# A change to a kernel

A Trainium2 kernel in raw Bass. Each change is traced through the code before it is run; then its result is given, and at the end why.

## The inputs

From the reference program:

~~~python
D_MODEL = 1024
BATCH = 1
SEQ = 256
DEPTH = 1
N_META = 16
HEAD_DIM = 64
ATTN_HEADS = (D_MODEL // 2) // HEAD_DIM
KV_HEADS = 2
GQA_GROUP = ATTN_HEADS // KV_HEADS
ATTN_WIDTH = ATTN_HEADS * HEAD_DIM
KV_WIDTH = KV_HEADS * HEAD_DIM
LRU_WIDTH = D_MODEL // 2
LRU_BLOCKS = 8
LRU_BLOCK = LRU_WIDTH // LRU_BLOCKS
LRU_C = 8.0
CONV_WIDTH = 4
WINDOW = 128
BLOCK = 128
PAD = BLOCK - N_META
MIX_WIDTH = ATTN_WIDTH + LRU_WIDTH
IN_WIDTH = ATTN_WIDTH + 2 * KV_WIDTH + 2 * LRU_WIDTH
D_FF = 4 * D_MODEL
EPS = 1e-6
NEG = -1e30
HEAD_DIM_2 = 128
N_HEADS_MOBA = 8
N_HEADS_GDN = 8
MOBA_WIDTH = N_HEADS_MOBA * HEAD_DIM_2
GDN_WIDTH = N_HEADS_GDN * HEAD_DIM_2
MOBA_BLOCK = 256
MOBA_TOPK = 3
MOBA_Q_CHUNK = 32
GDN_CHUNK = 64
ROPE_THETA = 10000.0
D_FF_2 = -(-8 * D_MODEL // (3 * 256)) * 256
PLE_DIM = 256
IN_SIZES = (MOBA_WIDTH, MOBA_WIDTH, MOBA_WIDTH, 3 * GDN_WIDTH, GDN_WIDTH,
            N_HEADS_GDN, N_HEADS_GDN, D_MODEL, D_MODEL)
IN_WIDTH_2 = int(sum(IN_SIZES))
def setup_inputs(seed=0):
    out = dict(first_inputs(seed))
    for name, value in second_inputs(seed + 1).items():
        if name != "x":
            out[name + "_2"] = value
    return out
def setup_inputs(seed=0):
    import zlib
    import numpy as np
    out = dict(_drawn_inputs(seed))
    spreads = {}
    factors = {'b_a': 30.738, 'b_x': 8.0, 'attn_sinks': 8.0}
    for name, (base, spread) in spreads.items():
        noise = np.random.default_rng([zlib.crc32(name.encode()), seed]).standard_normal(out[name].shape)
        drawn = base * np.exp(spread * noise) if base else spread * noise
        out[name] = __import__('jax').numpy.asarray(drawn.astype(out[name].dtype))
    for name, factor in factors.items():
        out[name] = (out[name] * factor).astype(out[name].dtype)
    return out
~~~

## The kernel

This version passes the check below. Parts that the changes do not touch are left out, as marked.

~~~python
from contextlib import ExitStack
import numpy as np
import concourse.bass as bass
from concourse import mybir
F32 = mybir.dt.float32
F32R = mybir.dt.float32r
ALU = mybir.AluOpType
ACT = mybir.ActivationFunctionType
AX = mybir.AxisListType.X
P = 128
D = 1024
KC = D // P
S = 256
META = 16
T1 = S + META
NT = S // P
EPS = 1e-6
NEG = -1e30
QH, KVH, HD1 = 8, 2, 64
WINDOW = 128
LRU = 512
LT = LRU // P
# ... lines 23 to 28 left out
REGION = 16128
SC1 = HD1 ** -0.5
# ... lines 31 to 35 left out
def constant_table():
# ... lines 37 to 42 left out
    for n in range(LEVELS):
        b = 1 << n
        low = (r // (2 * b) == k // (2 * b)) & (r % (2 * b) >= b) & (k % (2 * b) < b)
        at = C_LEV + n * P
# ... lines 47 to 85 left out
    n, before = [0, 0], []
# ... lines 87 to 99 left out
EMPTIED = bank_counts()
# ... lines 101 to 111 left out
        self.eng, self.sem, self.n, self.links = eng, sem, 0, 0
# ... lines 113 to 117 left out
    def link(self, ins):
        self.mark(ins)
        self.wait()
# ... lines 121 to 138 left out
def build(nc, A):
    ctx = ExitStack()
    with ctx:
        def sb(name, shape, dt=F32):
            return ctx.enter_context(nc.sbuf_tensor(name, shape, dt))
        def sem(name):
            return ctx.enter_context(nc.semaphore(name))
        ps = ctx.enter_context(nc.psum_tensor("ps", [P, 8, 512], F32))
        acc, fm, ma, mb = ps[:, 0:4, :], ps[:, 4:6, :], ps[:, 6, :], ps[:, 7, :]
# ... lines 148 to 152 left out
        xTh = sb("xTh", [P, KC, T1], F32R)
        xTl = sb("xTl", [P, KC, T1], F32R)
        yTh = sb("yTh", [P, KC, S], F32R)
        yTl = sb("yTl", [P, KC, S], F32R)
# ... lines 157 to 162 left out
        st = sb("st", [P, 32])
        nst = sb("nst", [P, 16])
        R = sb("R", [P, REGION])
        def carve(state, *shape):
            n = int(np.prod(shape))
            a = R[:, state[0]:state[0] + n]
            state[0] += n
            assert state[0] <= REGION, state
            if len(shape) == 2:
                return a.rearrange("p (a b) -> p a b", a=shape[0])
            if len(shape) == 3:
                return a.rearrange("p (a b c) -> p a b c", a=shape[0], b=shape[1])
            return a
        c1 = [0]
        u = carve(c1, NT, D)
        meta = carve(c1, D)
        xr_pad = carve(c1, LT, T1 + 3)
# ... lines 180 to 188 stand in the diff
        v1 = carve(c1, 3, P)
        wa_bd = carve(c1, LT, P)
        wx_bd = carve(c1, LT, P)
# ... lines 192 to 199 stand in the diff
        hid_t = carve(cf, 2, S)
        hid_q = carve(cf, 2, S)
        hid_h = y2[:, 0:4 * S].rearrange("p (a b c) -> p a b c", a=2, b=2)
        hid_l = y2[:, 4 * S:8 * S].rearrange("p (a b c) -> p a b c", a=2, b=2)
        c2 = [NT * D]
        ybh = y2[:, 0:KC * S].rearrange("p (k n) -> p k n", k=KC)
# ... lines 206 to 219 left out
        zr = carve(c2, NT, S)
# ... lines 221 to 266 left out
        ident = cst[:, C_IDENT:C_TRI]
# ... lines 268 to 270 left out
        emptied = [sem("fm0_emptied"), sem("fm1_emptied")]
# ... lines 272 to 275 left out
        win_loaded, vec_ps, vec_out = sem("window_masks_loaded"), sem("vectors_in_psum"), sem("vectors_ready")
# ... lines 277 to 280 left out
        act_chain, dve_chain, pool_chain = sem("act_chain"), sem("dve_chain"), sem("pool_chain")
        rows_done = sem("half_rows_done")
        stat = sem("norm_root_ready")
        u_ready = sem("u_ready")
        ut_ps = sem("uT_in_psum")
        ut_hi, ut_lo = sem("uT_hi_ready"), sem("uT_lo_ready")
# ... lines 287 to 299 stand in the diff
        ab_hi, ab_ps, ab_out, ab_act, g_ready, gc_ps, gc_act, gc_ready = (
            sem(n) for n in ("ab_w_hi", "ab_in_psum", "ab_ready", "ab_act", "g_ready", "gc_in_psum", "gc_exp", "gc_ready"))
        ab_lo = sem("ab_w_lo")
        rot_out, rope_out, s2_ps, s2_max, s2_exp, s2_p, p2T_ps, p2T_a, p2T_v, o2_ps, o2_hi, o2_lo = (
            sem(n) for n in ("rope_halves", "rope_ready", "moba_scores", "moba_max", "moba_exp", "moba_p", "moba_pT",
# ... lines 305 to 332 left out
        def _(sp):
# ... lines 334 to 350 left out
            for t in range(NT):
# ... lines 352 to 354 left out
            for n, name in enumerate(("conv_b", "b_a", "b_x", "lru_lambda")):
                sp.dma_start(vec_rows[4 + n:5 + n, :], A[name]).then_inc(small1, 16)
            load(P_Q, cols(w_in, 0, 2, 0))
            sp.dma_start(sink, A["attn_sinks"][0].partition_broadcast(P)).then_inc(small1, 16)
            load(P_Q + 1, cols(w_in, 0, 2, 1))
            sp.dma_start(cst[:, C_WIN0:C_COS], A["cst"][:, C_WIN0:C_COS]).then_inc(win_loaded, 16)
            for m in range(2):
# ... lines 362 to 368 stand in the diff
            for i in rounds(sp, 7):
                load(P_FF1 + 1, cols(w1, 0, 16, i * 2 + 1), 4, i)
                load(P_FF1 + 2, rows(w2, i * 2), 4, i)
                load(P_FF1 + 3, cols(w1, 0, 16, i * 2 + 2), 4, i)
                load(P_FF1 + 4, rows(w2, i * 2 + 1), 4, i)
# ... lines 374 to 376 left out
            for i in rounds(sp, PAIRS):
                for n, off in enumerate((IN2_Q, IN2_K, IN2_GA, IN2_V)):
                    load(P_MOBA + n, cols(w_in2, off, 4, i), 4, i)
            for i in rounds(sp, PAIRS):
                for n, off in enumerate((IN2_CONV, IN2_CONV + D, IN2_CONV + 2 * D, IN2_Z)):
# ... lines 382 to 384 left out
            for n, w in enumerate((A["w_proj_a_2"][0], A["w_proj_b_2"][0])):
# ... lines 386 to 405 left out
            sp.wait_ge(stored, 32 * NT)
# ... lines 407 to 409 left out
        def _(pool):
# ... lines 411 to 414 left out
            pool.memset(wa_bd[:, :, :], 0.0).then_inc(filled, 1)
            pool.memset(wx_bd[:, :, :], 0.0).then_inc(filled, 1)
# ... lines 417 to 446 left out
            def convolve(fu, stride, a, pair):
                if not (isinstance(pair, int) and pair == 0):
                    pool.wait_ge(cv_out, pair * 3)
                chp.link(pool.tensor_copy(cw.rearrange("p t (k j) -> p t k j", k=3),
                                          cw_all.rearrange("p t (k h) -> p t k h", k=3)[:, :, :, bass.ds(pair * 2, 2)]))
                for c in (1, 3, 5):
                    for b in range(2):
                        pool.wait_ge(emptied[b], along(AFTER[b], fu + c, stride, a))
                    if not (isinstance(pair, int) and pair == 0):
                        pool.wait_ge(silu_out, pair)
                    y = cvn[:, c - 1:c + 1, :]
                    for tap in range(4):
                        x = raw[:, c - 1:c + 1, tap:tap + S]
                        w = cw[:, tap, c - 1:c + 1].unsqueeze(2).to_broadcast([P, 2, S])
                        ins = pool.tensor_tensor(cvt if tap else y, x, w, ALU.mult)
                        if tap:
                            chp.link(ins)
                            ins = pool.tensor_tensor(y, y, cvt, ALU.add)
                        if tap < 3:
                            chp.link(ins)
                    ins.then_inc(cv_out, 1)
# ... lines 468 to 476 left out
        def _(act):
            ch = Chain(act, act_chain)
            def hi(pu, stride=0, i=0):
                p, j = pu // 2, pu % 2
                if p >= P_ALL:
                    return
                layout = PLAN[p][0]
                if not isinstance(i, int):
                    assert stride % (2 * UNITS) == 0 or stride == 12
                    assert PLAN[(pu + stride) // 2] == PLAN[p]
                if isinstance(i, int):
                    pu, i, stride = pu + stride * i, 0, 0
                    p, layout = pu // 2, PLAN[pu // 2][0]
                if j == 0:
                    act.wait_ge(w_loaded[SLOT[p]], along(LOADS, p, stride // 2, i))
                if pu >= UNITS or not isinstance(i, int):
                    act.wait_ge(unit_done, i * stride + (pu - UNITS + 1))
                act.activation(split_view(wh, pu % UNITS, layout), raw_unit(SLOT[p], j, layout), ACT.Copy).then_inc(w_hi, 1)
            def unit_wait(pu, stride=0, i=0):
                act.wait_ge(unit_done, i * stride + (pu + 1))
            def root(src, at):
                n = src.shape[0]
                ch.link(act.activation(junk[0:n, :], src, ACT.Square, accum_out=st[0:n, at:at + 1]))
                act.activation(st[0:n, at + 4:at + 5], st[0:n, at:at + 1], ACT.Sqrt, bias=eps[0:n, 0:1], scale=1.0 / D).then_inc(stat, 1)
            pieces = [1]
            def root_of(at):
                act.activation(nst[:, at + 3:at + 4], nst[:, at + 1:at + 2], ACT.Sqrt, bias=nst[:, at + 2:at + 3], scale=1.0 / D).then_inc(stat, 1)
# ... lines 504 to 527 left out
            act.dma_start(meta[0:META, :], A["meta_tokens"]).then_inc(meta_loaded, 16)
            act.dma_start(ident, A["cst"][:, C_IDENT:C_TRI]).then_inc(ident_loaded, 16)
# ... lines 530 to 541 left out
            act.activation(xTh[:, :, 0:META], ma[:, 0:KC * META].rearrange("p (k n) -> p k n", k=KC), ACT.Copy).then_inc(ut_hi, 1)
            for n in range(4):
                piece_hi(n, META)
            for n in range(2, 4):
                hi(n)
            unit_wait(0)
            for v in range(KVH):
                for half in range(2):
                    ins = act.activation(kT1[64 * half:64 * half + 64, v, :], fm[64 * v:64 * v + 64, 0, 0:T1], ACT.Copy)
            ins.then_inc(emptied[0], 1)
            hi(4)
            unit_wait(1)
            act.activation(v1[:, 0:2, :], ma[:, 0:256].rearrange("p (a b) -> p a b", a=2), ACT.Copy)
            act.activation(v1[0:META, 2, :], ma[0:META, 256:384], ACT.Copy).then_inc(v1_out, 1)
            hi(5)
            act.wait_ge(vec_out, 1)
            ch.link(act.activation(lam_t[:, 0, :], cwb[:, :, 7], ACT.Abs))
            act.activation(lam_t[:, 1, :], lam_t[:, 0, :], ACT.Exp, scale=-1.0).then_inc(lam_e, 1)
            act.wait_ge(filled, 4)
            for m in range(4):
# ... lines 562 to 624 stand in the diff
            hi(23)
            rows_root(0, 0)
            sums_root(0, 1, 21)
            piece_hi(0)
            piece_hi(1)
            rows_root(0, 1)
            hi(24)
            piece_hi(2)
            piece_hi(3)
            hi(25)
            def ffn1_hidden(fu, par, n0, stride=0, i=0):
                for j in range(2):
                    unit_wait(fu + j, stride, i)
                    act.activation(hid_t[:, j, :], fm[:, j, 0:S], ACT.Relu).then_inc(emptied[j], 1)
                    hi(fu + j + 4, stride, i)
# ... lines 640 to 665 left out
            act.activation(dt_row[:, 1, :], dt_row[:, 1, :], ACT.Exp).then_inc(ab_act, 1)
            act.wait_ge(ab_ps, 1)
            act.activation(junk[0:16, 0:S], ma[0:16, 0:S], ACT.Copy).then_inc(ab_sb, 1)
            def moba_unit(c, fu, stride, a, pair):
                unit_wait(fu, stride, a)
                if c < 4:
                    act.wait_ge(rope_out, pair) if not (isinstance(pair, int) and pair == 0) else None
                    act.activation(qk[:, c, :], fm[:, c % 2, 0:S], ACT.Copy).then_inc(emptied[c % 2], 1)
                elif c < 6:
                    if c == 4:
                        act.wait_ge(emptied[0], along(EMPTIED0, fu, stride, a))
                        act.wait_ge(emptied[1], along(EMPTIED1, fu, stride, a))
                        act.activation(rot[0:64, :, :], qk[64:128, :, :], ACT.Copy)
                        act.activation(rot[64:128, :, :], qk[0:64, :, :], ACT.Copy).then_inc(rot_out, 1)
                    act.activation(ga[:, bass.ds(pair * 2 + (c - 4), 1), :].rearrange("p a n -> p (a n)"),
                                   fm[:, c % 2, 0:S], ACT.Copy).then_inc(emptied[c % 2], 1)
                elif c == 7:
                    for t in range(NT):
                        act.activation(va[:, t, :], fm[:, t, 0:S], ACT.Copy).then_inc(emptied[t], 1)
                hi(fu + 4, stride, a)
            def gdn_unit(c, fu, stride, a, pair):
                unit_wait(fu, stride, a)
                later = not (isinstance(pair, int) and pair == 0)
                if c < 6:
                    if later:
                        act.wait_ge(cv_out, (pair - 1) * 3 + (c // 2 + 1))
                    act.activation(raw[:, c, 3:3 + S], fm[:, c % 2, 0:S], ACT.Copy).then_inc(emptied[c % 2], 1)
                elif c == 7:
                    if later:
                        act.wait_ge(sz_out, pair)
                    for t in range(NT):
                        act.activation(zr[:, t, :], fm[:, t, 0:S], ACT.Copy).then_inc(emptied[t], 1)
                hi(fu + 4, stride, a)
            def gateb_unit(c, fu, stride, a, pair):
                unit_wait(fu, stride, a)
                act.activation(gb_s[:, c, :], fm[:, c % 2, 0:S], ACT.Copy).then_inc(emptied[c % 2], 1)
                hi(fu + 4, stride, a)
            def moba_stage(s, a):
                if s == 2:
                    act.wait_ge(s2_max, a + 1)
                    for n, (lo_, hi_) in enumerate(((0, 256), (256, 384))):
                        for j in range(2):
                            ins = act.activation(p2[:, j, lo_:hi_], sm2[:, j, lo_:hi_], ACT.Exp,
                                                 bias=st[:, 16 + 2 * n + j:17 + 2 * n + j], accum_out=st[:, 8 + 2 * n + j:9 + 2 * n + j])
# ... lines 710 to 713 left out
                if s == 4:
                    act.wait_ge(o2_ps, a + 1)
                    act.activation(yTh[:, bass.ds(a * 2, 2), :], ma[:, :].rearrange("p (j n) -> p j n", j=2), ACT.Copy).then_inc(o2_hi, 1)
                    if isinstance(a, int) and a == PAIRS - 1:
                        decays(0)
            def start_inverse():
                act.activation(X_, ident.unsqueeze(1).to_broadcast([P, 4, P]), ACT.Copy).then_inc(inv_start, 1)
            def gdn_stage(s, a):
                if s == 0:
# ... lines 723 to 725 left out
                    for q in (1, 0):
                        act.activation(sq[:, q * 512:(q + 1) * 512], cv[:, 2 * q:2 * q + 2, :].rearrange("p a b -> p (a b)"),
                                       ACT.Square).then_inc(sq_out, 1)
                if s == 1:
                    act.preload_act_table_set("natural_log_exp_and_others")
                    for n, q in enumerate((1, 0)):
# ... lines 732 to 734 left out
                        act.activation(rq, rq, ACT.Exp, scale=-0.5).then_inc(rk_out, 1)
# ... lines 736 to 765 left out
                if s == 15:
                    act.wait_ge(emptied[0], along(EMPTIED0, 2 * P_GDN + 8, 8, a))
                    act.wait_ge(emptied[1], along(EMPTIED1, 2 * P_GDN + 8, 8, a))
# ... lines 769 to 784 left out
            def out_root(b):
# ... lines 786 to 790 left out
                act.activation(st[:, 4:8], st[:, 4:8], ACT.Exp, scale=-0.5).then_inc(og_out, 1)
            def out_hi(b):
                act.wait_ge(yT_ps, b + 1)
                dst = ybh[:, bass.ds(b * 2, 2), :].rearrange("p j (c n) -> p j c n", c=2)
                act.activation(dst, ma[:, :].rearrange("p (c j n) -> p j c n", c=2, j=2), ACT.Copy).then_inc(yb_hi, 1)
# ... lines 796 to 803 left out
            for c in range(8):
                moba_unit(c, M + c, 8, 0, 0)
                if c == 1:
                    act.wait_ge(ab_out, 1)
                    act.activation(g_all[:, 0, :, :], ma[:, 256:288].rearrange("p (t n) -> p t n", t=2)[:, :, 0:8], ACT.Sigmoid).then_inc(ab_act, 1)
# ... lines 809 to 814 left out
            act.activation(g_all[:, 3, :, :], gcs[:, 0], ACT.Exp).then_inc(gc_act, 1)
            act.wait_ge(gc_ready, 1)
            act.activation(g_all[:, 4, :, :], g_all[:, 6, :, :], ACT.Exp).then_inc(gc_act, 1)
# ... lines 818 to 826 left out
            act.activation(ga, ga, ACT.Sigmoid).then_inc(sig_a, 1)
            act.wait_ge(emptied[0], EMPTIED0[2 * P_PROJA])
            act.wait_ge(emptied[1], EMPTIED1[2 * P_PROJA])
            act.activation(gb_s, gb_s, ACT.Sigmoid).then_inc(sig_b, 1)
# ... lines 831 to 834 left out
            for q in range(2):
                act.wait_ge(mg_out, 4 * q + 4)
                act.activation(yTh[:, 4 * q:4 * q + 4, :], gb_s[:, 4 * q:4 * q + 4, :], ACT.Copy).then_inc(mg_hi, 1)
# ... lines 838 to 842 left out
            def ple_rows(t):
                unit_wait(2 * P_PLE + 1)
                act.activation(e_row[:, t, :], high[:, 2 * t:2 * t + 2, :].rearrange("p b n -> p (b n)"), ACT.Copy).then_inc(emptied[t], 1)
# ... lines 846 to 861 left out
            def silu_gate(fu, stride=0, i=0, k=0):
                for j in range(2):
                    unit_wait(fu + j, stride, i)
                    if k > 0:
                        act.wait_ge(swi_m, i * (stride // 3) + 2 * (k - 1) + j + 1)
                    act.activation(gate_s[:, j, :], fm[:, j, 0:S], ACT.Silu).then_inc(swi_a, 1)
# ... lines 868 to 886 left out
            act.activation(st[:, 20:22], st[:, 16:18], ACT.Sqrt, bias=eps[:, 0:1], scale=1.0 / D).then_inc(e_root, 1)
# ... lines 888 to 899 left out
            for n in range(2 * NT):
# ... lines 901 to 904 left out
                act.activation(u[:, n // 2, n % 2 * 512:n % 2 * 512 + 512], acc[:, n, :], ACT.Sigmoid).then_inc(fin_sig, 1)
        @block.vector
        def _(dve):
            ch = Chain(dve, dve_chain)
            link = ch.link
            TT, TS, STT = dve.tensor_tensor, dve.tensor_scalar, dve.scalar_tensor_tensor
            def lo(pu, stride=0, i=0):
                p, j = pu // 2, pu % 2
                if p >= P_ALL:
                    return
                if isinstance(i, int):
                    pu, i, stride = pu + stride * i, 0, 0
                    p = pu // 2
                layout = PLAN[p][0]
                dve.wait_ge(w_hi, i * stride + (pu + 1))
                TT(split_view(wl, pu % UNITS, layout), raw_unit(SLOT[p], j, layout),
                   split_view(wh, pu % UNITS, layout).bitcast(F32), ALU.subtract).then_inc(w_lo, 1)
# ... lines 922 to 936 left out
            def piece_lo(n, off=0):
# ... lines 938 to 940 left out
                TT(xTl[:, ks, off + t * P:off + (t + 1) * P], acc[:, n, :].rearrange("p (k n) -> p k n", n=P),
                   xTh[:, ks, off + t * P:off + (t + 1) * P].bitcast(F32), ALU.subtract).then_inc(ut_lo, 1)
            def add_rows(g, t):
# ... lines 944 to 946 left out
                for half in range(2):
# ... lines 948 to 954 left out
                    TT(h[:, t, cols_], h[:, t, cols_], u[:, t, cols_], ALU.add).then_inc(h_ready, 1)
            def norm_rows(g, t):
# ... lines 957 to 959 left out
                for half in range(2):
                    cols_ = slice(half * 512, half * 512 + 512)
                    STT(u[:, t, cols_], h[:, t, cols_], nst[:, 11 + 4 * t:12 + 4 * t], gain[:, (g + 1) % 2, cols_], ALU.mult, ALU.mult).then_inc(u_ready, 1)
# ... lines 963 to 965 left out
            STT(u[:, 0, :], h[:, 0, :], st[:, 4:5], gain[:, 0, :], ALU.mult, ALU.mult).then_inc(u_ready, 1)
            inverse(6, META)
            STT(meta[0:META, :], meta[0:META, :], st[0:META, 6:7], gain[0:META, 0, :], ALU.mult, ALU.mult).then_inc(u_ready, 1)
            inverse(5)
            STT(u[:, 1, :], h[:, 1, :], st[:, 5:6], gain[:, 0, :], ALU.mult, ALU.mult).then_inc(u_ready, 1)
# ... lines 971 to 975 left out
            for n in range(4):
                piece_lo(n, META)
            for n in range(2, 6):
                lo(n)
            dve.wait_ge(vec_ps, 1)
            dve.tensor_copy(cwb, mb[:, 0:8 * LT].rearrange("p (m n) -> p m n", m=LT)).then_inc(vec_out, 1)
            lo(6)
            dve.wait_ge(lam_e, 1)
            log1p(lam_t[:, 1, :], lam_t[:, 2, :], lam_t[:, 3, :], lam_t[:, 4, :])
            link(TS(lam_t[:, 5, :], cwb[:, :, 7], -1.0, 0.0, ALU.mult, ALU.max))
            link(TT(lam_t[:, 4, :], lam_t[:, 4, :], lam_t[:, 5, :], ALU.add))
            TS(lam_t[:, 6, :], lam_t[:, 4, :], 8.0, None, ALU.mult)
            TS(lam_t[:, 7, :], lam_t[:, 4, :], -8.0, None, ALU.mult).then_inc(sp_ready, 1)
            for n in range(7, 10):
                lo(n)
            def soft_scores(b):
                nk = (P + META, 2 * P)[b]
                mask = cst[:, (C_WIN0, C_WIN1)[b]:(C_WIN0, C_WIN1)[b] + nk]
                dve.wait_ge(s1_ps, b + 1)
# ... lines 995 to 1025 stand in the diff
                    dve.wait_ge(emptied[b], AFTER[b][7 + 2 * q])
                for m in (2 * q, 2 * q + 1):
                    ins = TS(xc[:, m, :], xr_pad[:, m, 0:T1], cwb[:, m, 0:1], cwb[:, m, 4:5], ALU.mult, ALU.add)
                link(ins)
                for tap in range(1, 4):
                    for m in (2 * q, 2 * q + 1):
                        ins = STT(xc[:, m, :], xr_pad[:, m, tap:tap + T1], cwb[:, m, tap:tap + 1], xc[:, m, :], ALU.mult, ALU.add)
                    if tap < 3:
                        link(ins)
# ... lines 1035 to 1074 stand in the diff
            add_rows(1, 1)
            piece_lo(0)
            piece_lo(1)
            norm_rows(1, 1)
            piece_lo(2)
            piece_lo(3)
            for n in range(23, 26):
                lo(n)
            def ffn1_hidden(fu, par, n0, stride=0, i=0):
                for j in range(2):
                    lo(fu + j + 4, stride, i)
                    dve.wait_ge(emptied[j], along(AFTER[j], fu + j, stride, i))
# ... lines 1087 to 1118 left out
            def rope(b):
# ... lines 1120 to 1124 left out
                TT(qr, qr, rot, ALU.add).then_inc(rope_out, 1)
            def moba_stage(s, a):
                if s == 1:
                    dve.wait_ge(s2_ps, a + 1)
                    mask = cst[:, C_MOBA:C_WIN0].unsqueeze(1).to_broadcast([P, 2, 384])
# ... lines 1130 to 1132 left out
                    TS(st[:, 16:20], st[:, 16:20], -1.0, None, ALU.mult).then_inc(s2_max, 1)
# ... lines 1134 to 1147 left out
                if s == 4:
                    dve.wait_ge(o2_hi, a + 1)
                    TT(yTl[:, bass.ds(a * 2, 2), :], ma[:, :].rearrange("p (j n) -> p j n", j=2),
                       yTh[:, bass.ds(a * 2, 2), :].bitcast(F32), ALU.subtract).then_inc(o2_lo, 1)
# ... lines 1152 to 1160 left out
            def gdn_stage(s, a):
# ... lines 1162 to 1178 left out
                if s == 4:
                    dve.wait_ge(kq_ps, a + 1)
                    STT(attnT, rows4(acc[:, 2, :]), SC2, dt_, ALU.mult, ALU.mult).then_inc(attn_out, 1)
                    STT(qeg, cv[:, 0:2, P:2 * P], SC2, eg, ALU.mult, ALU.mult).then_inc(qeg_out, 1)
# ... lines 1183 to 1188 left out
                if 5 <= s < 17 and s % 2 == 1:
                    lv = (s - 5) // 2 + 1
                    for g in range(2):
                        dve.wait_ge(lv_p[g], a * 6 + lv)
                        mask = cst[:, C_LEV + lv * P:C_LEV + (lv + 1) * P].unsqueeze(1).to_broadcast([P, 2, P])
# ... lines 1194 to 1203 left out
                if s == 17:
                    dve.wait_ge(uw_ps, a + 1)
                    TS(nwT, acc[:, 0, 0:256].rearrange("p (j n) -> p j n", j=2), -1.0, None, ALU.mult).then_inc(nw_out, 1)
# ... lines 1207 to 1214 left out
            def exponents(b):
                dve.wait_ge(gcb_ps, b + 1)
                TT(dt_, rows4(mb[:, :]), spread(cst[:, C_MUP:C_MLOW]), ALU.add)
                TT(dl_, spread(cst[:, C_MLOW:C_LEV]), rows4(mb[:, :]), ALU.subtract).then_inc(t12_out, 1)
# ... lines 1219 to 1225 left out
            def out_lo(b):
# ... lines 1227 to 1229 left out
                TT(dst, ma[:, :].rearrange("p (c j n) -> p j c n", c=2, j=2), hi_, ALU.subtract).then_inc(yb_lo, 1)
# ... lines 1231 to 1236 left out
            for c in range(8):
                pair_unit(c, M + c, 8, 0, 0)
                if c == 1:
                    dve.wait_ge(abT_ps, 1)
                    x_dt = tmp16[:, 0, :].rearrange("p (t n) -> p t n", t=2)
                    TT(x_dt, ma[:, 256:288].rearrange("p (t n) -> p t n", t=2)[:, :, 8:16],
                       dt_row[:, 0, :].unsqueeze(1).to_broadcast([P, 2, 8]), ALU.add).then_inc(ab_out, 1)
# ... lines 1244 to 1246 left out
                    STT(g_all[:, 5, :, :], tmp16[:, 5, :].rearrange("p (t n) -> p t n", t=2), -1.0,
                        dt_row[:, 1, :].unsqueeze(1).to_broadcast([P, 2, 8]), ALU.mult, ALU.mult).then_inc(g_ready, 1)
# ... lines 1249 to 1273 left out
            dve.wait_ge(emptied[0], EMPTIED0[2 * P_PROJB])
            dve.wait_ge(emptied[1], EMPTIED1[2 * P_PROJB])
            for m in range(KC):
# ... lines 1277 to 1279 left out
                ins.then_inc(emptied[m % 2], 1)
                dve.wait_ge(emptied[m % 2], AFTER[m % 2][pu])
                TT(gb_s[:, m, :], gb_s[:, m, :], ga[:, m, :], ALU.add).then_inc(mg_out, 1)
                lo(pu + 4)
            for q in range(2):
                dve.wait_ge(mg_hi, q + 1)
                TT(yTl[:, 4 * q:4 * q + 4, :], gb_s[:, 4 * q:4 * q + 4, :], yTh[:, 4 * q:4 * q + 4, :].bitcast(F32), ALU.subtract).then_inc(mg_lo, 1)
# ... lines 1287 to 1304 left out
            def hid2_mul(fu, stride=0, i=0, k=0):
                for j in range(2):
# ... lines 1307 to 1311 left out
                    TT(hid2[:, j, :], gate_s[:, j, :], (ma, mb)[j][:, 0:S], ALU.mult).then_inc(swi_m, 1)
# ... lines 1313 to 1339 left out
            for t in range(NT):
                STT(e_row[:, t, :], e_row[:, t, :], st[:, 20 + t:21 + t], gain[:, 0, :], ALU.mult, ALU.mult).then_inc(e_out, 1)
            dve.wait_ge(e_out, NT)
            for n in range(2 * NT):
                t, at = n // 2, slice(n % 2 * 512, n % 2 * 512 + 512)
                dve.wait_ge(fin_sig, n + 1)
                link(TT(u[:, t, at], u[:, t, at], e_row[:, t, at], ALU.mult))
                TT(u[:, t, at], u[:, t, at], h[:, t, at], ALU.add).then_inc(fin_out, 1)
        @block.tensor
        def _(pe):
            mm = pe.matmul
            def unit_ready(pu, stride=0, i=0):
                pe.wait_ge(w_lo, i * stride + (pu + 1))
            def bank_ready(j, pu, stride=0, i=0):
                n = along((EMPTIED0, EMPTIED1)[j], pu, stride, i)
                if not isinstance(n, int) or n > 0:
                    pe.wait_ge(emptied[j], n)
# ... lines 1357 to 1364 left out
            def fm_steps(pu, xh, xl, off, n, col=0, stride=0, i=0):
                unit_ready(pu, stride, i)
                bank_ready(pu % 2, pu, stride, i)
                a, b = (split_view(w, pu % UNITS, "cols") for w in (wh, wl))
                for k in range(KC):
                    last = three(fm[:, pu % 2, col:col + n], a[:, k, :], b[:, k, :], xh[:, k, off:off + n], xl[:, k, off:off + n],
                                 k == 0, k == KC - 1)
                    if k == KC - 1:
                        last.then_inc(unit_done, 1)
                    yield
# ... lines 1375 to 1389 left out
            def run(steps):
                for _ in steps:
                    pass
            def acc_unit(pu, xh, xl, first, last_, stride=0, i=0, into=acc):
                unit_ready(pu, stride, i)
                a, b = wh[:, pu % UNITS, :], wl[:, pu % UNITS, :]
                for t in range(NT):
                    for half in range(2):
                        last = three_tok(into[:, 2 * t + half, :], xh[:, t * P:(t + 1) * P], xl[:, t * P:(t + 1) * P],
                                         a[:, half * 512:(half + 1) * 512], b[:, half * 512:(half + 1) * 512], first, last_, group=False)
                last.then_inc(unit_done, 1)
            def acc_tail(pus, xs, last_=True, opens=False):
                for t in range(NT):
                    for n, (pu, (xh, xl)) in enumerate(zip(pus, xs)):
                        if t == 0:
                            unit_ready(pu)
                        a, b = wh[:, pu % UNITS, :], wl[:, pu % UNITS, :]
                        for half in range(2):
                            last = three_tok(acc[:, 2 * t + half, :], xh[:, t * P:(t + 1) * P], xl[:, t * P:(t + 1) * P],
                                             a[:, half * 512:(half + 1) * 512], b[:, half * 512:(half + 1) * 512], False,
                                             n == len(pus) - 1, group=False)
                            if n == len(pus) - 1 and 2 * t + half < 3:
                                last.then_inc(rows_done, 1)
                        if t == 1:
                            last.then_inc(unit_done, 1)
# ... lines 1415 to 1443 left out
            run(fm_steps(0, xTh, xTl, 0, T1))
            unit_ready(1)
            a, b = (split_view(w, 1, "cols") for w in (wh, wl))
            for t, (off, n) in enumerate(((META, P), (META + P, P), (0, META))):
                for k in range(KC):
                    last = three_tok(ma[0:n, t * P:(t + 1) * P], xTh[:, k, off:off + n], xTl[:, k, off:off + n], a[:, k, :], b[:, k, :],
# ... lines 1450 to 1452 left out
            for m in range(LT):
                last = pe.transpose(mb[:, 8 * m:8 * m + 8], vec_rows[0:8, m * P:(m + 1) * P], ident[0:8, 0:8])
            last.then_inc(vec_ps, 1)
            for m in range(4):
                run(fm_steps(2 + m, xTh, xTl, META, S))
# ... lines 1458 to 1517 stand in the diff
                for j in range(2):
                    run(fm_steps(fu + j, xTh, xTl, 0, S, stride=stride, i=i))
            def ffn1_down(fu, par, n0, stride=0, i=0, last_=False):
                pe.wait_ge(hid_lo, i * (stride // 2) + 2 * n0 + 2)
                for j in range(2):
                    acc_unit(fu + j, hid_h[:, par, j, :], hid_l[:, par, j, :], False, last_ and j == 1, stride, i)
            def open_acc():
                for q in range(4):
                    mm(acc[:, q, 0:2], zero_r[:, :], junk0, start=True, stop=False, skip_group_check=True)
            junk0 = ident[:, 0:2]
            first_unit(fm_steps(F, xTh, xTl, 0, S))
            run(fm_steps(F + 1, xTh, xTl, 0, S))
# ... lines 1530 to 1590 left out
            def gdn_stage(s, a):
                if s == 1:
                    for n, q in enumerate((1, 0)):
                        pe.wait_ge(sq_out, a * 2 + (n + 1))
                        mm(acc[:, q, :], ones[:, :], sq[:, q * 512:(q + 1) * 512], start=True, stop=True).then_inc(ssq_ps, 1)
# ... lines 1596 to 1779 left out
def kernel(**inputs):
# ... lines 1781 to 1790 left out
    aps["cst"] = nc.dram_tensor("constants_dram", table.shape, F32, kind="ExternalInput").ap()
# ... lines 1792 to 1795 left out
~~~

## The check

Each version is built for the chip and then run in the instruction-level simulator with its race detector on. The run must end, and the outputs must be finite and agree with the reference within bounds. A version can fail by a data race, a semaphore race, a deadlock, NaN or inf, wrong values, a read of memory that it has not written, or a refusal by the build. The simulator fills memory that was never written with NaN and refuses most reads of bytes that still belong to an earlier tile.

## Change 1, to the kernel above

~~~diff
--- before.py
+++ after.py
@@ -180,9 +180,9 @@
         xc = carve(c1, LT, T1)
         r_g = carve(c1, LT, T1)
         i_g = carve(c1, LT, T1)
-        th_ = carve(c1, LT, T1)
         a_ = carve(c1, LT, T1)
-        a2 = carve(c1, LT, T1)
+        late_ = carve(c1, 2 * LT * T1)
+        th_, a2 = (late_[:, n * LT * T1:(n + 1) * LT * T1].rearrange("p (a b) -> p a b", a=LT) for n in range(2))
         gy = carve(c1, LT, S)
         qT1 = carve(c1, 4, S)
         kT1 = carve(c1, KVH, T1)
@@ -192,8 +192,11 @@
         cwb = carve(c1, LT, 8)
         lam_t = carve(c1, 8, LT)
         sink = carve(c1, QH)
+        sx = carve(c1, 2, 24)
+        o1 = carve(c1, NT, 4 * P)
         vec_rows = a2.rearrange("p a b -> p (a b)")[0:8, 0:LRU]
-        p1 = R[:, 0:NT * D].rearrange("p (a b) -> p a b", a=QH)
+        p1 = [R[:, 0:NT * D].rearrange("p (a b) -> p a b", a=QH),
+              late_[0:P, 0:NT * D].rearrange("p (a b) -> p a b", a=QH)]
         junk = sb("junk", [P, D])
         pT1 = [x.rearrange("p (a b c) -> p a b c", a=4, b=2) for x in (meta, junk[:, :])]
         cf = [NT * D + D]
@@ -287,13 +290,14 @@
         h_ready = sem("h_ready")
         v1_out = sem("v1_ready")
         lam_e, sp_ready, xc_ready = sem("lam_exp_ready"), sem("softplus_ready"), sem("conv_ready")
+        i_ps, scores_read, o1_ps, o1_rows = (sem(n) for n in ("lru_input_gate_in_psum", "attn1_scores_read", "attn1_o", "attn1_o_rows"))
         r_ps, tanh_out, a_out, m2_out, mult_out = (
             sem(n) for n in ("lru_gates_in_psum", "lru_tanh_ready", "lru_a_ready",
                              "lru_mult2_ready", "lru_mult_ready"))
         rec_out, rec_hi, rec_lo = sem("rec_ready"), sem("rec_hi_ready"), sem("rec_lo_ready")
         s1_ps, s1_max, s1_exp, p1T_ps, p1T_out, o1T_ps, o1T_hi, o1T_lo = (
             sem(n) for n in ("attn1_scores", "attn1_max", "attn1_exp", "attn1_pT", "attn1_pT_ready", "attn1_oT", "attn1_oT_hi", "attn1_oT_lo"))
-        i_act, p_ready = sem("lru_input_gate_ready"), sem("attn1_p_ready")
+        i_act = sem("lru_input_gate_ready")
         s1_sink, gelu_out = sem("attn1_sink_exp"), sem("gelu_ready")
         hid_s, hid_hi, hid_lo = (sem(n) for n in ("hid_square", "hid_hi", "hid_lo"))
         ab_sb, abT_ps = sem("ab_copied"), sem("ab_rows")
@@ -362,7 +366,7 @@
                 load(P_XR + m, cols(w_in, 768, 2, m))
             for m in range(2):
                 load(P_YR + m, cols(w_in, 1280, 2, m))
-            for n, m in enumerate((2, 3, 0, 1)):
+            for n, m in enumerate(range(4)):
                 load(P_OUT1 + n, rows(A["w_out"][0], m))
             w1, w2 = A["w_ff1"][0], A["w_ff2"][0]
             load(P_FF1, cols(w1, 0, 16, 0))
@@ -562,63 +566,64 @@
                 unit_wait(2 + m)
                 act.activation(qT1[:, m, :], fm[:, m % 2, 0:S], ACT.Copy).then_inc(emptied[m % 2], 1)
                 hi(6 + m)
-            def soft(b):
+            def soft(b, heads):
                 nk = (P + META, 2 * P)[b]
                 act.wait_ge(s1_max, b + 1)
-                for hh in range(QH):
-                    act.activation(p1[:, hh, 0:nk], p1[:, hh, 0:nk], ACT.Exp, bias=st[:, 16 + hh:17 + hh],
-                                   accum_out=st[:, 8 + hh:9 + hh]).then_inc(s1_exp, 1)
-                act.activation(st[:, 24:32], st[:, 24:32], ACT.Exp).then_inc(s1_sink, 1)
+                for hh in heads:
+                    act.activation(p1[b][:, hh, 0:nk], p1[b][:, hh, 0:nk], ACT.Exp, bias=sx[:, b, 8 + hh:9 + hh],
+                                   accum_out=sx[:, b, hh:hh + 1]).then_inc(s1_exp, 1)
+                if QH - 1 in heads:
+                    act.activation(sx[:, b, 16:24], sx[:, b, 16:24], ACT.Exp).then_inc(s1_sink, 1)
             def pT_copy(b):
                 act.wait_ge(p1T_ps, 2 * b + 1)
-                act.activation(pT1[0], ps[:, 4 * b:4 * b + 2, :].rearrange("p b (h c n) -> p (b h) c n", h=2, c=2), ACT.Copy).then_inc(p1T_out, 1)
+                act.activation(pT1[0], ps[:, 0:2, :].rearrange("p b (h c n) -> p (b h) c n", h=2, c=2), ACT.Copy).then_inc(p1T_out, 1)
             def oT_hi(b):
                 act.wait_ge(o1T_ps, b + 1)
-                act.activation(yTh[:, 0:4, b * P:(b + 1) * P], ma[:, :].rearrange("p (k n) -> p k n", k=4), ACT.Copy).then_inc(o1T_hi, 1)
+                act.activation(yTh[:, 0:4, b * P:(b + 1) * P], mb[:, :].rearrange("p (k n) -> p k n", k=4), ACT.Copy).then_inc(o1T_hi, 1)
+            def gelu_unit(m):
+                unit_wait(10 + m)
+                act.activation(gy[:, m, :], fm[:, m % 2, 0:S], ACT.Copy).then_inc(emptied[m % 2], 1)
+                hi(14 + m)
             act.wait_ge(filled, 4)
             for m in range(LT):
                 unit_wait(6 + m)
                 act.activation(xr_pad[:, m, 3:3 + T1], fm[:, m % 2, 0:T1], ACT.Copy).then_inc(emptied[m % 2], 1)
                 hi(10 + m)
-                if m == 1:
-                    soft(0)
-            for m in range(2):
-                unit_wait(10 + m)
-                act.activation(gy[:, m, :], fm[:, m % 2, 0:S], ACT.Copy).then_inc(emptied[m % 2], 1)
-                hi(14 + m)
+                if m < 2:
+                    soft(0, range(4 * m, 4 * m + 4))
+            soft(1, range(QH))
+            gelu_unit(0)
+            pT_copy(0)
+            gelu_unit(1)
             act.preload_act_table(ACT.Sigmoid)
             for m in range(LT):
                 act.wait_ge(r_ps, m + 1)
                 act.activation(r_g[:, m, :], fm[:, m % 2, 0:T1], ACT.Sigmoid, bias=cwb[:, m, 5:6]).then_inc(emptied[m % 2], 1)
-                act.activation(i_g[:, m, :], (ma, mb)[m % 2][:, 0:T1], ACT.Sigmoid, bias=cwb[:, m, 6:7]).then_inc(i_act, 1)
-            pT_copy(0)
+                act.wait_ge(i_ps, m + 1)
+                act.activation(i_g[:, m, :], ma[:, 0:T1], ACT.Sigmoid, bias=cwb[:, m, 6:7]).then_inc(i_act, 1)
             act.wait_ge(sp_ready, 1)
             for b in range(2):
                 act.wait_ge(emptied[b], EMPTIED[GATE_UNIT][b])
             for m in range(LT):
+                act.activation(a_[:, m, :], r_g[:, m, :], ACT.Exp, scale=lam_t[:, 7, m:m + 1]).then_inc(a_out, 1)
+            pT_copy(1)
+            act.wait_ge(p1T_ps, 4)
+            for m in range(LT):
                 act.activation(th_[:, m, :], r_g[:, m, :], ACT.Tanh, scale=lam_t[:, 6, m:m + 1]).then_inc(tanh_out, 1)
-            for m in range(LT):
-                act.activation(a_[:, m, :], r_g[:, m, :], ACT.Exp, scale=lam_t[:, 7, m:m + 1]).then_inc(a_out, 1)
-            act.wait_ge(a_out, LT)
-            act.activation(a2, a_, ACT.Square).then_inc(a_out, 1)
-            for m in range(2):
-                unit_wait(12 + m)
-                act.activation(gy[:, 2 + m, :], fm[:, m % 2, 0:S], ACT.Copy).then_inc(emptied[m % 2], 1)
-                hi(16 + m)
+            oT_hi(0)
+            gelu_unit(2)
             act.preload_act_table(ACT.Sqrt)
-            oT_hi(0)
             act.wait_ge(m2_out, 1)
             act.activation(a2, th_, ACT.Sqrt).then_inc(mult_out, 1)
+            gelu_unit(3)
+            oT_hi(1)
             for b in range(2):
                 act.wait_ge(emptied[b], EMPTIED[14][b])
             act.activation(gy, gy, ACT.Gelu_apprx_tanh).then_inc(gelu_out, 1)
             act.wait_ge(rec_out, 1)
             act.activation(yTh[:, 4:8, :], gy, ACT.Copy).then_inc(rec_hi, 1)
-            soft(1)
             for n in range(14, 18):
                 hi(n + 4)
-            pT_copy(1)
-            oT_hi(1)
             act.preload_act_table(ACT.Sqrt)
             sums_root(0, 0, 21)
             hi(22)
@@ -995,31 +1000,31 @@
                 dve.wait_ge(win_loaded, 16)
                 dve.wait_ge(small1, 16 * 6)
                 sinks = sink.rearrange("p (m b) -> p b m", b=2)
-                tops = st[:, 16:24].rearrange("p (b m) -> p b m", b=2)
-                gaps = st[:, 24:32].rearrange("p (b m) -> p b m", b=2)
-                sc_ps = ps[:, 4 * b:4 * b + 4, :].rearrange("p b (h n) -> p (b h) n", h=2)
-                link(STT(p1[:, :, 0:nk], sc_ps[:, :, 0:nk], SC1, mask.unsqueeze(1).to_broadcast([P, QH, nk]), ALU.mult, ALU.add))
-                if b:
-                    dve.wait_ge(s1_exp, QH * b)
-                link(dve.tensor_reduce(st[:, 16:24], p1[:, :, 0:nk], AX, ALU.max))
+                tops = sx[:, b, 8:16].rearrange("p (b m) -> p b m", b=2)
+                gaps = sx[:, b, 16:24].rearrange("p (b m) -> p b m", b=2)
+                sc_ps = ps[:, 0:4, :].rearrange("p b (h n) -> p (b h) n", h=2)
+                STT(p1[b][:, :, 0:nk], sc_ps[:, :, 0:nk], SC1, mask.unsqueeze(1).to_broadcast([P, QH, nk]), ALU.mult, ALU.add).then_inc(scores_read, 1)
+                dve.wait_ge(scores_read, b + 1)
+                link(dve.tensor_reduce(sx[:, b, 8:16], p1[b][:, :, 0:nk], AX, ALU.max))
                 link(TT(tops, tops, sinks, ALU.max))
                 link(TT(gaps, sinks, tops, ALU.subtract))
-                TS(st[:, 16:24], st[:, 16:24], -1.0, None, ALU.mult).then_inc(s1_max, 1)
+                TS(sx[:, b, 8:16], sx[:, b, 8:16], -1.0, None, ALU.mult).then_inc(s1_max, 1)
             def soft_sums(b):
                 dve.wait_ge(s1_sink, b + 1)
                 dve.wait_ge(s1_exp, QH * (b + 1))
-                link(TT(st[:, 8:16], st[:, 8:16], st[:, 24:32], ALU.add))
-                link(dve.reciprocal(st[:, 8:16], st[:, 8:16]))
-                nk = (P + META, 2 * P)[b]
-                for hh in range(QH):
-                    ins = TS(p1[:, hh, 0:nk], p1[:, hh, 0:nk], st[:, 8 + hh:9 + hh], None, ALU.mult)
-                ins.then_inc(p_ready, 1)
+                link(TT(sx[:, b, 0:8], sx[:, b, 0:8], sx[:, b, 16:24], ALU.add))
+                link(dve.reciprocal(sx[:, b, 0:8], sx[:, b, 0:8]))
             def pT_copy(b):
                 dve.wait_ge(p1T_ps, 2 * b + 2)
-                dve.tensor_copy(pT1[1], ps[:, 4 * b + 2:4 * b + 4, :].rearrange("p b (h c n) -> p (b h) c n", h=2, c=2)).then_inc(p1T_out, 1)
+                dve.tensor_copy(pT1[1], ps[:, 2:4, :].rearrange("p b (h c n) -> p (b h) c n", h=2, c=2)).then_inc(p1T_out, 1)
+            def o_rows(b):
+                dve.wait_ge(o1_ps, b + 1)
+                weight = sx[:, b, 0:8].rearrange("p (o j) -> p j o", o=2).unsqueeze(3).to_broadcast([P, 4, 2, 64])
+                TT(o1[:, b, :].rearrange("p (j o d) -> p j o d", j=4, o=2), mb[:, :].rearrange("p (j o d) -> p j o d", j=4, o=2),
+                   weight, ALU.mult).then_inc(o1_rows, 1)
             def oT_lo(b):
                 dve.wait_ge(o1T_hi, b + 1)
-                TT(yTl[:, 0:4, b * P:(b + 1) * P], ma[:, :].rearrange("p (k n) -> p k n", k=4),
+                TT(yTl[:, 0:4, b * P:(b + 1) * P], mb[:, :].rearrange("p (k n) -> p k n", k=4),
                    yTh[:, 0:4, b * P:(b + 1) * P].bitcast(F32), ALU.subtract).then_inc(o1T_lo, 1)
             def convolve(q):
                 for b in range(2):
@@ -1035,40 +1040,42 @@
                 ins.then_inc(xc_ready, 1)
             soft_scores(0)
             lo(10)
+            convolve(0)
+            soft_scores(1)
             lo(11)
-            convolve(0)
+            soft_sums(0)
+            pT_copy(0)
+            convolve(1)
             lo(12)
             lo(13)
-            convolve(1)
-            lo(14)
-            soft_sums(0)
-            lo(15)
+            soft_sums(1)
+            o_rows(0)
             dve.wait_ge(i_act, LT)
             dve.wait_ge(xc_ready, 2)
             link(TT(xc, i_g, xc, ALU.mult))
-            pT_copy(0)
+            pT_copy(1)
+            dve.wait_ge(a_out, LT)
+            link(TT(a2, a_, a_, ALU.mult))
             dve.wait_ge(tanh_out, LT)
-            dve.wait_ge(a_out, LT + 1)
             STT(th_, a2, 1.0, th_, ALU.add, ALU.mult).then_inc(m2_out, 1)
-            lo(16)
-            lo(17)
             oT_lo(0)
+            lo(14)
+            lo(15)
+            o_rows(1)
             dve.wait_ge(mult_out, 1)
             link(TT(xc, a2, xc, ALU.mult))
             for m in range(LT):
                 ins = dve.tensor_tensor_scan(r_g[:, m, :], a_[:, m, :], xc[:, m, :], 0.0, ALU.mult, ALU.add)
             link(ins)
+            oT_lo(1)
+            lo(16)
+            lo(17)
             dve.wait_ge(gelu_out, 1)
             TT(gy, gy, r_g[:, :, META:T1], ALU.mult).then_inc(rec_out, 1)
             dve.wait_ge(rec_hi, 1)
             TT(yTl[:, 4:8, :], gy, yTh[:, 4:8, :].bitcast(F32), ALU.subtract).then_inc(rec_lo, 1)
-            soft_scores(1)
-            lo(18)
-            soft_sums(1)
-            for n in range(19, 22):
+            for n in range(18, 22):
                 lo(n)
-            pT_copy(1)
-            oT_lo(1)
             add_rows(1, 0)
             lo(22)
             norm_rows(1, 0)
@@ -1458,60 +1465,78 @@
             chunks = (((0, META, 2), (META, P, 0)), ((0, P, 0), (P, P, 1)))
             def scores(b):
                 nk, k0 = ((P + META, 0), (2 * P, META))[b]
+                if b:
+                    pe.wait_ge(scores_read, b)
                 for hh in range(QH):
                     at_ = (hh % 2) * 4 + hh // 2
                     part = slice(64 * (hh % 2), 64 * (hh % 2) + 64)
-                    last = mm(ps[:, 4 * b + at_ // 2, (at_ % 2) * 256:(at_ % 2) * 256 + nk], qT1[part, hh // 2, b * P:(b + 1) * P],
+                    last = mm(ps[:, at_ // 2, (at_ % 2) * 256:(at_ % 2) * 256 + nk], qT1[part, hh // 2, b * P:(b + 1) * P],
                               kT1[part, hh // 4, k0:k0 + nk], start=True, stop=True)
                 last.then_inc(s1_ps, 1)
             def p_transposes(b):
-                pe.wait_ge(p_ready, b + 1)
+                pe.wait_ge(scores_read, 2)
+                if b:
+                    pe.wait_ge(p1T_out, 2 * b)
                 for hh in range(QH):
+                    if hh % 4 == 0:
+                        pe.wait_ge(s1_exp, QH * b + hh + 4)
                     for c, (at, n, _) in enumerate(chunks[b]):
-                        last = pe.transpose(ps[0:n, 4 * b + hh // 2, (hh % 2) * 256 + c * P:(hh % 2) * 256 + c * P + P], p1[:, hh, at:at + n], ident)
+                        last = pe.transpose(ps[0:n, hh // 2, (hh % 2) * 256 + c * P:(hh % 2) * 256 + c * P + P], p1[b][:, hh, at:at + n], ident)
                     if hh % 4 == 3:
                         last.then_inc(p1T_ps, 1)
             def outputs(b):
                 pe.wait_ge(p1T_out, 2 * b + 2)
+                if b:
+                    pe.wait_ge(o1T_lo, b)
                 for odd in range(2):
-                    for kv in range(KVH):
+                    for j in range(4):
+                        head = 2 * j + odd
                         for c, (at, n, vt) in enumerate(chunks[b]):
-                            last = mm(ma[64 * odd:64 * odd + 64, kv * 256:(kv + 1) * 256], v1[0:n, vt, 64 * kv:64 * kv + 64],
-                                      pT1[odd][0:n, 2 * kv:2 * kv + 2, c, :], start=c == 0, stop=c == 1)
+                            last = mm(mb[:, head * 64:(head + 1) * 64], pT1[odd][0:n, j, c, :], v1[0:n, vt, 64 * (j // 2):64 * (j // 2) + 64],
+                                      start=c == 0, stop=c == 1)
+                last.then_inc(o1_ps, 1)
+            def output_transposes(b):
+                pe.wait_ge(o1_rows, b + 1)
+                for q in range(4):
+                    last = pe.transpose(mb[:, q * P:(q + 1) * P], o1[:, b, q * P:(q + 1) * P], ident)
                 last.then_inc(o1T_ps, 1)
+            def rec_unit(m):
+                run(fm_steps(6 + m, xTh, xTl, 0, T1))
+            def gelu_unit(m):
+                run(fm_steps(10 + m, xTh, xTl, META, S))
             for b in range(2):
                 pe.wait_ge(emptied[b], EMPTIED[6][b])
             scores(0)
-            for m in range(LT):
-                run(fm_steps(6 + m, xTh, xTl, 0, T1))
-            for m in range(2):
-                run(fm_steps(10 + m, xTh, xTl, META, S))
+            rec_unit(0)
+            rec_unit(1)
+            scores(1)
+            rec_unit(2)
+            rec_unit(3)
+            p_transposes(0)
+            gelu_unit(0)
+            gelu_unit(1)
+            pe.wait_ge(v1_out, 1)
+            pe.wait_ge(vec_out, 1)
+            outputs(0)
             pe.wait_ge(small3, 64)
             for m in range(LT):
                 pe.wait_ge(xc_ready, m // 2 + 1)
                 pe.wait_ge(emptied[m % 2], EMPTIED[GATE_UNIT][m % 2] - LT // 2 + m // 2)
-                if m == 0:
-                    pe.wait_ge(v1_out, 1)
-                elif m > 1:
-                    pe.wait_ge(i_act, m - 1)
-                mm(fm[:, m % 2, 0:T1], wa_bd[:, m, :], xc[:, m, :], start=True, stop=True)
-                mm((ma, mb)[m % 2][:, 0:T1], wx_bd[:, m, :], xc[:, m, :], start=True, stop=True).then_inc(r_ps, 1)
-            p_transposes(0)
-            for m in range(2):
-                run(fm_steps(12 + m, xTh, xTl, META, S))
-            pe.wait_ge(i_act, LT)
-            outputs(0)
-            pe.wait_ge(o1T_lo, 1)
-            for b in range(2):
-                pe.wait_ge(emptied[b], EMPTIED[14][b])
-            scores(1)
+                mm(fm[:, m % 2, 0:T1], wa_bd[:, m, :], xc[:, m, :], start=True, stop=True).then_inc(r_ps, 1)
+                if m:
+                    pe.wait_ge(i_act, m)
+                mm(ma[:, 0:T1], wx_bd[:, m, :], xc[:, m, :], start=True, stop=True).then_inc(i_ps, 1)
+            p_transposes(1)
+            output_transposes(0)
+            gelu_unit(2)
+            outputs(1)
+            gelu_unit(3)
+            output_transposes(1)
+            pe.wait_ge(o1T_lo, 2)
+            for n in range(4):
+                acc_unit(2 * P_OUT1 + n, yTh[:, n, :], yTl[:, n, :], n == 0, False)
             pe.wait_ge(rec_lo, 1)
-            for n in range(4):
-                acc_unit(2 * P_OUT1 + n, yTh[:, 4 + n, :], yTl[:, 4 + n, :], n == 0, False)
-            p_transposes(1)
-            outputs(1)
-            pe.wait_ge(o1T_lo, 2)
-            acc_tail(range(2 * P_OUT1 + 4, 2 * P_OUT1 + 8), [(yTh[:, k, :], yTl[:, k, :]) for k in range(4)])
+            acc_tail(range(2 * P_OUT1 + 4, 2 * P_OUT1 + 8), [(yTh[:, k, :], yTl[:, k, :]) for k in range(4, 8)])
             transposes(u, u_ready, 3)
             F = 2 * P_FF1
             def ffn1_up(fu, stride=0, i=0):
~~~

### Trace

1. Hunks in order.
 - Carves: `a_` moves ahead of `late_` (2176 floats), which holds `th_` and `a2`. `sx` and `o1` are new, and `p1` becomes two buffers, the second over `late_`.
 - Semaphores: `i_ps`, `scores_read`, `o1_ps` and `o1_rows` added, `p_ready` dropped.
 - SP: w_out loads go in order 0..3.
 - ACT: softmax split by heads, gates on fm and ma only, Square removed, new order.
 - DVE: statistics in `sx`, normalisation moved to `o_rows`, Square moved here, new order.
 - PE: both score blocks in banks 0-3, outputs as rows in mb (bank 7) and then transposed, attention half of w_out first.

2. Space. Through `i_g`: 2048+1024+1100+3·1088 = 7436. Then `a_` 8524, `late_` 10700, `gy` 11724, `qT1` 12748, `kT1` 13292, `v1` 13676, both block diagonals 14700, `cwb` and `lam_t` 14764, `sink` 14772, `sx` 14820, `o1` 15844. REGION is 16128 floats, so 284 floats (1136 bytes) remain. It fits.

3. Does `p1[1]` = `late_[.., 0:2048]` overwrite live data? `vec_rows` lies in `a2`. PE reads it before `vec_ps`, and DVE passes `dve.wait_ge(vec_ps, 1)` long before `soft_scores(1)`. At the other end, ACT writes `th_` after `act.wait_ge(p1T_ps, 4)`, and DVE writes `a2` after `pT_copy(1)`, which waits for `2 * b + 2` = 4. The eight transposes of block 1 have then finished. DVE also passed `s1_exp` 16, so no exp is writing there. Both ends are closed.

4. Banks 0-3. `scores(0)` fills them; the STT reads them and increments `scores_read` to 1. `scores(1)` has `pe.wait_ge(scores_read, b)` = 1. `p_transposes(0)` waits for 2, so block 1 has also been read out. `p_transposes(1)` waits for `p1T_out` 2. Could ACT's two copies alone make that 2? ACT's second copy needs `p1T_ps` 3, which only `p_transposes(1)` gives, so the value 2 needs one copy from each engine. The row halves still split by bank: even heads go to banks 0-1, odd heads to 2-3. Two row tiles therefore do not meet in a bank, the hazard the Trainium skill's PSUM page describes.

5. Is any unwritten PSUM read? In block 0 chunk 0 the transpose writes 16 partitions, while `pT_copy` reads 128. The columns 0..127 of each 256-column slot hold earlier scores on every partition, so they are finite. The matmul takes `0:n`, which is 16 rows.

6. Softmax statistics. For b=0, ACT runs heads 0-3, then 4-7, and exps the sink only in the second call; `s1_exp` is 8 and `s1_sink` 1. PE waits are 4, 8, 12, 16. `tops` is negated after the linked `gaps`, so the bias is ready at `s1_max`. Reciprocals are linked before `o_rows`. `sx` has its own columns per block, so block 1 cannot disturb block 0.

7. Head order. Slot = odd·4 + j for head 2j+odd. `pT1[odd][.., j, c, :]` matches it; V uses `j // 2` = head//4, as the scores use `hh // 4`. Output columns are `head * 64`. `weight` reads `sx` as `(o j) -> p j o`, index o·4+j, and multiplies the columns `(j o d)`. All have shape [128,4,2,64]; only mb is in PSUM. Three free dimensions on a tensor_tensor already occur in `out_lo`. Transposing 128-column slice q gives partition odd·64+d, the layout the old code put in `yTh[:, k]`.

8. mb order. `outputs(0)` follows `vec_out`. `o_rows(0)` waits for `o1_ps`; the transposes wait for `o1_rows` 1. ACT reads after `o1T_ps` 1, DVE after `o1T_hi` 1, and `outputs(1)` waits for `o1T_lo` 1. Block 1 repeats with 2. Every reader finishes before PE writes again, and ACT and DVE reads of bank 7 are serial. Accumulation groups run one head at a time with `start=c == 0`, so clearing the bank's bits hurts no open sum.

9. `pT1` reuse: `pT_copy(1)` overwrites what `outputs(0)` reads. PE issues `outputs(0)` before `p_transposes(1)`, and the Trainium skill's TensorE page states that matmuls complete in program order. `p1T_ps` 3 thus covers them.

10. Gates. fm order on ACT is still units 6-9, 10, 11, four gates, 12, 13, so the `EMPTIED` counts keep their meaning. ma: the first write follows `v1_out`, and later ones wait for `i_act` m = 1, 2, 3, each covering the preceding read. ACT waits `r_ps` and `i_ps` separately. DVE changes `xc` after `i_act` 4, so after both matmuls of m=3.

11. Recurrence. `a2` waits for `a_out` 4 and is linked; the STT waits for `tanh_out` 4; ACT's Sqrt writes `a2` after `m2_out`. The scan writes `r_g` after both ACT readers were waited for. The formula is unchanged.

12. Deadlock, run by hand.
 - PE: scores(0), units 6, 7, scores(1). DVE runs scores(0), lo(10), convolve(0), and this last needs units 6 and 7, whose lo parts are already done. ACT reaches `soft(0)` after `s1_max` 1.
 - Middle: DVE `pT_copy(0)` needs units 8, 9 and `s1_exp` 8, both available. ACT gelu_unit(0) needs unit 10, with lo(10) done; gelu_unit(1) needs lo(11), which precedes DVE's `pT_copy(0)`. `o_rows(0)` needs `outputs(0)`, fed by both copies.
 - Late: ACT `oT_hi(0)` needs `o_rows(0)`, already past. gelu_unit(2), (3) need lo(12), lo(13), both past. DVE `oT_lo(0)` needs no `m2_out` consumer. `outputs(1)` gets `o1T_lo` 1, DVE `o_rows(1)` follows, then unit 13, transposes(1), `oT_hi(1)`, `oT_lo(1)`. lo(16), lo(17) precede `gelu_out`.
 - Last: PE runs units 14-17 without `rec_lo`, so hi(18) onward is released; lo(18..21) follow `rec_lo`. hi covers 14..17, then 18..21; lo covers 10..22 once each. No cycle appears.

13. Output projection. Loads 0..3 make units 14..17 rows k=0..3, with `yTh[:, n, :]` after `o1T_lo` 2, and the tail takes k 4..7 after `rec_lo`. acc is free, since `outputs(1)` waited for `p1T_out` 4. Bodies of `bank_counts` and the later `c2` carves are left out; nothing printed writes the new `o1` bytes early.

14. Weighing. The riskiest new access is `p1[1]` over `th_` and `a2`, closed by `act.wait_ge(p1T_ps, 4)` and DVE's `pT_copy(1)`. Next is mb's reuse, closed by `o1_rows` and `o1T_lo`. No fault was found in the printed lines, so the forecast is a pass, with some doubt left for the unprinted region users.

Verdict before the run: it passes the check (chance of passing: 83 in 100).

### Result

The version passed the check. It also gave the right result on a Trainium2 chip.

## Why change 1 passed

A near version failed with a data race:

~~~text
RaceCondition: Single-core race (core 0)
WRITE(R) without proper synchronization with prior op READ(R) which is PE instruction #429, but this WRITE is only synchronized with PE instructions through #428.
Prior Instruction I-3734 :  PE Matmult wait:S[attn1_exp]>=16 out=[dt.float32@ps_set+1024:[[4096, 128], [1, 128]]] in=[dt.float32@cst_set:[[2704, 128], [1, 128]], dt.float32@R_set+9548:[[16128, 128], [1, 128]]] start_tensor_calc=True stop_tensor_calc=True is_transpose=True tile_size=(128, 128) tile_position=(0, 0) 
[cut]
~~~

From that version to this one:

~~~diff
--- before.py
+++ after.py
@@ -608,4 +608,5 @@
                 act.activation(a_[:, m, :], r_g[:, m, :], ACT.Exp, scale=lam_t[:, 7, m:m + 1]).then_inc(a_out, 1)
             pT_copy(1)
+            act.wait_ge(p1T_ps, 4)
             for m in range(LT):
                 act.activation(th_[:, m, :], r_g[:, m, :], ACT.Tanh, scale=lam_t[:, 6, m:m + 1]).then_inc(tanh_out, 1)
~~~

The riskiest spot is the second score buffer. `p1[1]` starts at float 8524 of `R`, where `late_` also holds `th_` (8524 to 9611) and `a2`. PE must finish reading it before ACT writes the tanh.

ACT's `pT_copy(1)` waits only for `p1T_ps` 3, which PE gives after heads 0 to 3. Head 4 starts at 8524 + 4·256 = 9548, still inside `th_`, so its first transpose reads 9548 to 9675. The `th_` slice for m = 3 is 9340 to 9611, so the two share 64 floats.

`act.wait_ge(p1T_ps, 4)` holds the tanh until heads 4 to 7 are transposed as well. The near version lacks only that line. Its message names PE #429, a transpose reading `R_set+9548` after `attn1_exp` >= 16, which is head 4, chunk 0. It says the write is ordered only through #428, which matches the last transpose of head 3 behind count 3. The message does not name the writer; the tanh for m = 3 is likely, since it alone in `th_` overlaps that read.

The `a2` half is covered separately: DVE squares into it after its own `pT_copy(1)`, which waits for count 4.

The deciding rule comes from the message: a write by one engine must be synchronised with another engine's earlier reads of the same bytes. The counts come from the code. This version also gave the right result on the chip.

The trace in hindsight. The forecast was right. Step 3 decided it: it quotes `act.wait_ge(p1T_ps, 4)` for `th_` and DVE's `2 * b + 2` = 4 for `a2`, and step 14 ranks this as the riskiest access. The near run confirms that the first wait is needed. One count in step 3 is wrong: block 1 has eight heads with two chunks each, so sixteen transposes, not eight, have finished at `p1T_ps` 4. The ordering argued there still holds. The carve sums recount to 15844 of 16128 floats.

Step 13 left open the body of `bank_counts` and the later `c2` carves. Step 12's release of `hi(18)` also rests on `UNITS`, whose value is not printed. The pass settles these for this version: it builds, ends and agrees with the reference in the simulator, and the chip result was right too.

To carry over. When a buffer is laid over others that are written later, compare each overwriting instruction's address range with the last read that its semaphore count covers. A count that releases half of the heads, enough for a PSUM copy, may not release the SBUF source of the other half.
